# A change to a kernel

A Trainium2 kernel in Tile. Each change is traced through the code before it is run; then its result is given, and at the end why.

## The inputs

From the reference program:

~~~python
D_MODEL = 1024
BATCH = 1
SEQ = 256
DEPTH = 1
D_MIX = D_MODEL
D_MLSTM = D_MIX // 2
D_DIFF = D_MIX - D_MLSTM
ML_HEADS = 4
ML_HD = D_MLSTM // ML_HEADS
CONV_W = 4
CHUNK = 128
DA_HEADS = 4
DA_VD = D_DIFF // DA_HEADS
DA_QD = DA_VD // 2
Q_BLOCK = 128
REL_BUCKETS = 32
REL_MAX_DIST = 128
N_GROUPS = 4
EXP_PER_GROUP = 8
N_EXPERTS = N_GROUPS * EXP_PER_GROUP
TOP_K_FINE = 2
D_FF_EXP = 512
EPS = 1e-6
SUBLN_EPS = 1e-5
IN_COLS = 3 * D_MLSTM + 3 * D_DIFF
kernel_name = 'hybrid_mlstm_diffattn_hmoe'
_drawn_inputs = setup_inputs
def setup_inputs(seed: int = 0) -> dict:
    key = jax.random.key(seed)
    ks = jax.random.split(key, 32)
    f32 = jnp.float32
    def nrm(k, shape, sc):
        return jax.random.normal(k, shape, f32) * sc
    L = DEPTH
    b_i = nrm(ks[7], (L, ML_HEADS), 0.1)
    b_f = jnp.linspace(3.0, 6.0, ML_HEADS, dtype=f32)[None, :] + nrm(ks[8], (L, ML_HEADS), 0.01)
    return {
        'x': nrm(ks[0], (BATCH, SEQ, D_MODEL), 1.0),
        'w_in': nrm(ks[1], (L, D_MODEL, IN_COLS), D_MODEL ** -0.5),
        'conv_w': nrm(ks[2], (L, CONV_W, D_MLSTM), CONV_W ** -0.5),
        'conv_b': nrm(ks[3], (L, D_MLSTM), 0.01),
        'w_mq': nrm(ks[4], (L, ML_HEADS, ML_HD, ML_HD), ML_HD ** -0.5),
        'w_mk': nrm(ks[5], (L, ML_HEADS, ML_HD, ML_HD), ML_HD ** -0.5),
        'w_mgate': nrm(ks[6], (L, 3 * D_MLSTM, 2 * ML_HEADS), 0.1 * (3 * D_MLSTM) ** -0.5),
        'b_mgate': jnp.concatenate([b_i, b_f], axis=-1),
        'm_norm_g': 1.0 + nrm(ks[9], (L, D_MLSTM), 0.02),
        'm_skip': 1.0 + nrm(ks[10], (L, D_MLSTM), 0.02),
        'lambda_qk': nrm(ks[11], (L, 4, DA_QD), 0.1),
        'da_norm_g': 1.0 + nrm(ks[12], (L, DA_VD), 0.02),
        'rel_bias': nrm(ks[13], (REL_BUCKETS, DA_HEADS), 0.2),
        'w_out': nrm(ks[14], (L, D_MIX, D_MODEL), D_MIX ** -0.5),
        'norm1_g': 1.0 + nrm(ks[15], (L, D_MODEL), 0.02),
        'norm2_g': 1.0 + nrm(ks[16], (L, D_MODEL), 0.02),
        'w_rg': nrm(ks[17], (L, D_MODEL, N_GROUPS), D_MODEL ** -0.5),
        'b_rg': nrm(ks[18], (L, N_GROUPS), 0.01),
        'w_re': nrm(ks[19], (L, D_MODEL, N_GROUPS, EXP_PER_GROUP), D_MODEL ** -0.5),
        'b_re': nrm(ks[20], (L, N_GROUPS, EXP_PER_GROUP), 0.01),
        'w_eg': nrm(ks[21], (L, N_EXPERTS, D_MODEL, D_FF_EXP), D_MODEL ** -0.5),
        'w_eu': nrm(ks[22], (L, N_EXPERTS, D_MODEL, D_FF_EXP), D_MODEL ** -0.5),
        'w_ed': nrm(ks[23], (L, N_EXPERTS, D_FF_EXP, D_MODEL), D_FF_EXP ** -0.5),
        'normf_g': 1.0 + nrm(ks[24], (D_MODEL,), 0.02),
    }
def setup_inputs(seed=0):
    import zlib
    import numpy as np
    out = dict(_drawn_inputs(seed))
    spreads = {}
    factors = {'conv_b': 3.477,
     'm_norm_g': 13.716,
     'm_skip': 27.27,
     'da_norm_g': 11.427,
     'b_rg': 15.374,
     'b_re': 20.548,
     'normf_g': 8.111,
     'norm2_g': 5.242}
    for name, (base, spread) in spreads.items():
        noise = np.random.default_rng([zlib.crc32(name.encode()), seed]).standard_normal(out[name].shape)
        drawn = base * np.exp(spread * noise) if base else spread * noise
        out[name] = __import__('jax').numpy.asarray(drawn.astype(out[name].dtype))
    for name, factor in factors.items():
        out[name] = (out[name] * factor).astype(out[name].dtype)
    return out
~~~

## The kernel

This version passes the check below. Parts that the changes do not touch are left out, as marked.

~~~python
import math
from contextlib import ExitStack, nullcontext
import numpy as np
import concourse.bass as bass
import concourse.tile as tile
from concourse import mybir
from concourse._compat import with_exitstack
F32 = mybir.dt.float32
BF16 = mybir.dt.bfloat16
F32R = mybir.dt.float32r
I32 = mybir.dt.int32
U32 = mybir.dt.uint32
AF = mybir.ActivationFunctionType
OP = mybir.AluOpType
AX = mybir.AxisListType
P = 128
S = 256
NT = 2
D = 1024
KD = 8
H = 4
NE = 32
NR = 40
NG = 4
EPG = 8
FF = 512
CAP = 64
NEG = -1.0e30
BIG = 1.0e4
EPS = 1e-6
SUB_EPS = 1e-5
LAM_INIT = 0.2
SET_EXP_LN = "natural_log_exp_and_others"
NWA, NWB, NWZ = 6, 11, 6
NPJ = 4
NST = 4
NWARM, NW1, NW2, NW3, NW5 = 9, 2, 10, 4, (8, 4, 4, 3)
NL = 3
A_ID, A_COL, A_N = 0, 128, 128 + 53
R_CW, R_CB, R_MN, R_MS, R_DA, R_N1, R_N2, R_NF = 0, 16, 20, 24, 28, 29, 37, 45
B_IO, B_N2, B_CAP, B_KM, B_KC, B_KEEP = 0, 64, 72, 104, 136, 176
B_TRI, B_ONE, B_IG, B_WR, B_RB, B_N = 176, 304, 432, 464, 784, 824
N_FIX, N_PAIRED = 4, 12
M_WQ, M_WK, M_WG, M_SEL, M_BG, M_BKT, M_REL, M_LAM, M_MASK, M_N = 0, 512, 1024, 1408, 1444, 1445, 1829, 1833, 2089, 2345
def packed(i):
    p = np.arange(P)
    a = np.zeros((P, A_N), np.float32)
    a[:, A_ID:A_ID + P] = np.eye(P)
    c = a[:, A_COL:]
    c[:, R_CW:R_CW + 16] = i["conv_w"].reshape(16, P).T
    for r, name, n in ((R_CB, "conv_b", 4), (R_MN, "m_norm_g", 4), (R_MS, "m_skip", 4), (R_DA, "da_norm_g", 1),
                       (R_N1, "norm1_g", 8), (R_N2, "norm2_g", 8),
                       (R_NF, "normf_g", 8)):
        c[:, r:r + n] = i[name].reshape(n, P).T
    b = np.zeros((P, B_N), np.float32)
    b[:, B_TRI:B_TRI + P] = p[:, None] < p[None, :]
    b[:, B_ONE:B_ONE + P] = 1.0
    b[:, B_IO:B_IO + CAP] = np.arange(CAP)
    b[:, B_IG:B_IG + NE] = np.arange(NE) // EPG
    wr = b[:, B_WR:B_WR + KD * NR].reshape(P, KD, NR)
    wr[:, :, :NG] = i["w_rg"].reshape(KD, P, NG).transpose(1, 0, 2)
    wr[:, :, 8:] = i["w_re"].reshape(KD, P, NE).transpose(1, 0, 2)
    b[:, B_RB:B_RB + NG] = i["b_rg"].reshape(1, NG)
    b[:, B_RB + NG:B_RB + 8] = NEG
    b[:, B_RB + 8:B_RB + NR] = i["b_re"].reshape(1, NE)
    b[:, B_N2:B_N2 + KD] = i["norm2_g"].reshape(P, KD)
    e = np.arange(NE)
    b[:, B_CAP:B_CAP + NE] = np.where(e < N_PAIRED, 0, -CAP // 2)
    km, kc = np.where(e < N_FIX, 0, NE), np.where(e < N_FIX, 1e6 - e, NE - 1 - e)
    b[:, B_KM:B_KM + NE], b[:, B_KC:B_KC + NE] = km, kc
    for r in range(2):
        b[r * NE:(r + 1) * NE, B_KC + NE:B_KC + NE + 4] = np.stack([km, kc, e, 0 * e + r * NE], 1)
    m = np.zeros((P, M_N), np.float32)
    m[:, M_MASK:M_MASK + P] = np.where(p[:, None] <= p[None, :], 0.0, NEG)
    m[:, M_WQ:M_WQ + H * P] = i["w_mq"].reshape(H, P, P).transpose(1, 0, 2).reshape(P, H * P)
    m[:, M_WK:M_WK + H * P] = i["w_mk"].reshape(H, P, P).transpose(1, 0, 2).reshape(P, H * P)
    m[:, M_WG:M_WG + 12 * 32].reshape(P, 12, 32)[:, :, :8] = i["w_mgate"].reshape(12, P, 8).transpose(1, 0, 2)
    for j in range(8):
        m[j::32, M_SEL + (j if j < 4 else 28 + j)] = 1.0
    m[0:4, M_BG], m[32:36, M_BG] = i["b_mgate"].reshape(8)[0:4], i["b_mgate"].reshape(8)[4:8]
    n = 255 - np.arange(384)
    nn = np.maximum(n, 0)
    large = 16 + (np.log(np.maximum(nn, 1).astype(np.float32) / np.float32(16))
                  / np.float32(math.log(8.0)) * np.float32(16)).astype(np.int32)
    bkt = np.where(nn < 16, nn, np.minimum(large, 31))
    for j in range(384):
        m[bkt[j] if n[j] >= 0 else 32, M_BKT + j] = 8.0 if n[j] >= 0 else NEG
    m[:32, M_REL:M_REL + H] = i["rel_bias"]
    m[32, M_REL:M_REL + H] = 1.0
    m[:, M_LAM:M_LAM + 256] = i["lambda_qk"].reshape(1, 256)
    return {"pack_a": a, "pack_b": b, "pack_m": m}
@with_exitstack
def kernel_body(ctx: ExitStack, tc: tile.TileContext,
                       x, w_in, w_out, w_eg, w_eu, w_ed, pack_a, pack_b, pack_m, out, dbg=None):
    nc = tc.nc
    V, A, G, T, SY = nc.vector, nc.scalar, nc.gpsimd, nc.tensor, nc.sync
    PS = bass.MemoryType.PSUM
    def dap(t, off, ap):
        return bass.AP(tensor=t.tensor, offset=t.offset + off, ap=ap)
    cp = ctx.enter_context(tc.tile_pool(name="cp", bufs=1, side="left"))
    wa = ctx.enter_context(tc.tile_pool(name="wa", bufs=NWA, side="left"))
    dr = ctx.enter_context(tc.tile_pool(name="dr", bufs=1, space=bass.MemoryType.DRAM))
    bx = ExitStack()
    p1, p2, p3, p4 = (bx.enter_context(tc.tile_pool(name=f"p{i}", bufs=1, side="left")) for i in range(1, 5))
    bj, bz = ExitStack(), ExitStack()
    psj = bj.enter_context(tc.tile_pool(name="psj", bufs=1, space=PS, side="left"))
    px = bz.enter_context(tc.tile_pool(name="px", bufs=1, side="right"))
    pc = bz.enter_context(tc.tile_pool(name="pc", bufs=1, side="right"))
    pz = bz.enter_context(tc.tile_pool(name="pz", bufs=1, side="right"))
    py = bz.enter_context(tc.tile_pool(name="py", bufs=1, side="right"))
    ps = bz.enter_context(tc.tile_pool(name="ps", bufs=1, space=PS, side="right"))
    A.preload_act_table_set(SET_EXP_LN)
    warm = cp.tile([P, P], BF16, name="warm")
    V.memset(warm, 1.0)
    ca = cp.tile([P, A_N], F32, name="ca")
    cb = cp.tile([P, B_KEEP], F32, name="cb")
    R1 = py.tile([P, S], F32, name="R1")
    cr = py.tile([P, B_N - B_KEEP], F32, name="cr")
    cm = p1.tile([P, M_MASK], F32, name="cm")
    mask = p2.tile([P, S], F32, name="mask")
    xs = p4.tile([P, NT, D], F32, name="xs")
    A.dma_start(ca, pack_a)
    ident = ca[:, A_ID:A_ID + P]
    one = cr[:, B_ONE - B_KEEP:B_ONE - B_KEEP + P]
    iota = cb[:, B_IO:B_IO + CAP]
    def col(i):
        return ca[:, A_COL + i:A_COL + i + 1]
    def pj():
        return psj.tile([P, 512], F32, name="pj", tag="pj", bufs=NPJ)
    def pm():
        return ps.tile([P, 512], F32, name="pm", tag="pm", bufs=8 - NPJ)
    def t4(shape, dt=F32, name="t4"):
        return p1.tile(shape, dt, name=name, tag="t4", bufs=2)
    behind = [None, None]
    def rstd_of(ss, n, scale, eps, tag="rs"):
        v, r, y = (cp.tile([P, n], F32, name=tag + c, tag=tag + c, bufs=2 if tag == "rs" else 1) for c in "vry")
        o = cp.tile([P, n], F32, name=tag + "o", tag=tag + "o", bufs=6 if tag == "rs" else 1)
        behind[1] = V.tensor_scalar(v, ss, scale, eps, op0=OP.mult, op1=OP.add)
        A.activation(r, v, AF.Ln)
        behind[0] = A.activation(r, r, AF.Exp, scale=-0.5)
        V.scalar_tensor_tensor(y, r, -1.0, r, op0=OP.mult, op1=OP.mult)
        V.tensor_scalar(r, r, 0.5, None, op0=OP.mult)
        V.tensor_tensor(y, y, v, op=OP.mult)
        V.scalar_tensor_tensor(o, y, 3.0, r, op0=OP.add, op1=OP.mult)
        return o
    def row_of(c, r):
        p_ = pm()
        for t in range(NT):
            T.matmul(p_[:, t * P:(t + 1) * P], c[:, t:t + 1].to_broadcast([P, P]), ident, start=True, stop=True)
        V.tensor_copy(r, p_[:, :S])
        return r
    def w_half():
        return wa.tile([P, 4, 512], F32, name="w", tag="w")
    def keep_warm(n, pw, after=None):
        wide = warm[:, None, :].to_broadcast([P, 4, P])
        for _ in range(n):
            if after is None:
                T.matmul(pw, warm, wide, start=True, stop=True)
            else:
                with tc.issue_after(after.ins):
                    after = T.matmul(pw, warm, wide, start=True, stop=True)
    keep_warm(NWARM, pm())
    NIN = 3 * D
    blocks = {}
    def load_x(k):
        SY.dma_start(xs[:, :, k * P:(k + 2) * P], dap(x, k * P, [[D, P], [P * D, NT], [1, 2 * P]]))
    def load_block(c0, pieces=((4,), (4,))):
        hs = []
        for hf in range(2):
            w = w_half()
            i = 0
            for n in pieces[hf]:
                if c0 == 0 and i % 2 == 0:
                    load_x(4 * hf + i)
                SY.dma_start(w[:, i:i + n], dap(w_in, (4 * hf + i) * P * NIN + c0, [[NIN, P], [P * NIN, n], [1, 512]]))
                i += n
            hs.append(w)
        blocks[c0] = hs
# ... lines 179 to 184 left out
    hH = p3.tile([P, KD, S], F32R, name="hH")
    hL = p3.tile([P, KD, S], F32R, name="hL")
    ss1 = p4.tile([P, NT], F32, name="ss1")
    def two(k):
        return [(pz, px)[k % 2].tile([P, 512], F32R, name=n, tag=n, bufs=NST // 2) for n in ("wh", "wl")]
    def split(raw, to):
        wh, wl = to
        with tc.high_priority():
            A.activation(wh, raw, AF.Copy)
            V.tensor_tensor(wl, raw, wh.bitcast(F32), op=OP.subtract)
        return wh, wl
    def x_T(k2):
        pt = pm()
        for t in range(NT):
            for j in range(2):
                k = 2 * k2 + j
                T.transpose(pt[:, j * S + t * P:j * S + (t + 1) * P], xs[:, t, k * P:(k + 1) * P], ident)
        for j in range(2):
            k = 2 * k2 + j
            A.activation(hH[:, k], pt[:, j * S:(j + 1) * S], AF.Copy, scale=col(R_N1 + k))
            V.scalar_tensor_tensor(hL[:, k], pt[:, j * S:(j + 1) * S], col(R_N1 + k), hH[:, k].bitcast(F32),
                                   op0=OP.mult, op1=OP.subtract)
    def proj_T(c0, behind={}):
        o = [pj() for _ in range(2)]
        for k2 in range(4):
            if c0 == 0:
                x_T(k2)
            for k in (2 * k2, 2 * k2 + 1):
                wh, wl = split(blocks[c0][k // 4][:, k % 4], two(k))
                with tc.issue_after(behind[k].ins) if k in behind else nullcontext():
                    for m in range(4):
                        om = o[m // 2][:, (m % 2) * S:(m % 2 + 1) * S]
# ... lines 217 to 222 left out
    def proj_tok(c0):
        o = [pj() for _ in range(NT)]
        for k in range(KD):
            wh, wl = split(blocks[c0][k // 4][:, k % 4], two(k))
            for t in range(NT):
                ts = slice(t * P, (t + 1) * P)
                T.matmul(o[t], hH[:, k, ts], wh, start=(k == 0), stop=False)
                T.matmul(o[t], hL[:, k, ts], wh, start=False, stop=False)
                T.matmul(o[t], hH[:, k, ts], wl, start=False, stop=(k == KD - 1))
        return o
    cpad = t4([P, H, S + 3], name="cpad")
    V.memset(cpad[:, :, 0:3], 0.0)
    cT = pc.tile([P, H, S], F32, name="cT")
# ... lines 236 to 238 left out
        A.activation(t4([P, D], name="sq"), xs[:, t], AF.Square, accum_out=ss1[:, t:t + 1])
    r1 = rstd_of(ss1, NT, 1.0 / D, EPS)
    row_of(r1, R1)
    with tc.high_priority():
        pt = pm()
        T.matmul(pt[:H, :384], cm[:33, M_REL:M_REL + H], cm[:33, M_BKT:M_BKT + 384], start=True, stop=True)
        brow = p1.tile([H, 384], F32, name="brow")
        V.tensor_copy(brow, pt[:H, :384])
        bdr = dr.tile([H, P, 384], F32, name="bdr")
        SY.dma_start(bdr, brow[:, None, :].to_broadcast([H, P, 384]))
        bt = p2.tile([P, H, S], F32, name="bt")
        SY.dma_start(bt, bass.AP(tensor=bdr.tensor, offset=bdr.offset + 127, ap=[[383, P], [P * 384, H], [1, S]]))
# ... lines 251 to 264 left out
    ld = p4.tile([P, 2], F32, name="ld")
    lp = p1.tile([P, 2, 64], F32, name="lp")
# ... lines 267 to 269 left out
    nlam = p4.tile([P, 1], F32, name="nlam")
    V.tensor_tensor(nlam, ld[:, 1:2], ld[:, 0:1], op=OP.subtract)
    V.tensor_scalar(nlam, nlam, -LAM_INIT, None, op0=OP.add)
    va = p2.tile([P, NT, H, P + 1], F32, name="va")
# ... lines 274 to 278 left out
    qk = p2.tile([P, H, 2, S], F32, name="qk")
    qT, kT = qk[:, :, 0], qk[:, :, 1]
    for h in range(H):
        pq = pm()
        T.matmul(pq[:, :S], cm[:, M_WQ + h * P:M_WQ + (h + 1) * P], cT[:, h], start=True, stop=True)
        T.matmul(pq[:, S:], cm[:, M_WK + h * P:M_WK + (h + 1) * P], cT[:, h], start=True, stop=True)
        (V.tensor_copy if h % 2 else A.copy)(qk[:, h], pq.rearrange("p (i s) -> p i s", i=2))
    vT = t4([P, H, S], name="vT")
    for h2 in range(2):
# ... lines 288 to 298 left out
    gp = p1.tile([P, S], F32, name="gp")
# ... lines 300 to 302 left out
    def gt(name):
        return p1.tile([4, S], F32, name=name)
    gi, gf, ga, bb, mm = (gt(n) for n in ("gi", "gf", "ga", "bb", "mm"))
    lf, ones_r = ga, one[:4, 0:1].to_broadcast([4, S])
    nm = p1.tile([4, S], F32, name="nm")
    nmH, nmL = (p2.tile([4, S], F32R, name=n) for n in ("nmH", "nmL"))
    id4 = p2.tile([4, 4], F32R, name="id4")
    A.copy(id4, ident[:4, :4])
    A.activation(gi, pg[0:4, :S], AF.Identity, bias=cm[0:4, M_BG:M_BG + 1])
    A.activation(gf, pg[32:36, :S], AF.Identity, bias=cm[32:36, M_BG:M_BG + 1])
    A.activation(ga, gf, AF.Abs)
    A.activation(ga, ga, AF.Exp, scale=-1.0)
    A.activation(ga, ga, AF.Ln, bias=1.0)
    V.scalar_tensor_tensor(lf, gf, 0.0, ga, op0=OP.min, op1=OP.subtract)
    aa = p1.tile([4, 2, S], F32, name="aa")
# ... lines 318 to 328 left out
    ac = p4.tile([P, 2, NT, H], F32, name="ac")
    V.tensor_copy(ac, pt[:, :16].rearrange("p (i t h) -> p i t h", i=2, t=NT))
    enm = p4.tile([P, NT, H], F32, name="enm")
    A.activation(enm, ac[:, 1], AF.Exp, scale=-1.0)
    qdT = p2.tile([P, H, S], F32, name="qdT")
    kdT = p2.tile([P, H, S], F32, name="kdT")
# ... lines 335 to 340 left out
    for h in range(H):
        V.tensor_tensor(kdT[:, h], o[h], R1, op=OP.mult)
    Es, pe = [], None
    for h in range(H):
        pM = pm()
        for n in (nmH, nmL):
            with nullcontext() if pe is None else tc.issue_after(pe.ins):
                pe = T.matmul(pM[:, :S], id4[:, h:h + 1].to_broadcast([4, P]), n, start=(n is nmH), stop=(n is nmL))
        E = p2.tile([P, S + P], F32, name="E", tag="E", bufs=H)
        V.scalar_tensor_tensor(E[:, :S], pM[:, :S], ac[:, 0, 0, h:h + 1], mask, op0=OP.add, op1=OP.add)
# ... lines 351 to 353 left out
    vd = p3.tile([P, NT, 512], F32, name="vd")
# ... lines 355 to 363 left out
    hn = py.tile([P, NT, H, P + 1], F32, name="hn", tag="hn")
    st6 = p4.tile([P, H, NT, 6], F32, name="st6")
    mv = p4.tile([P, H, NT, 2], F32, name="mv")
    r_h = p4.tile([P, H, NT], F32, name="r_h")
    v_h = p4.tile([P, H, NT], F32, name="v_h")
    yH = pz.tile([P, KD, S], F32R, name="yH")
    yL = pz.tile([P, KD, S], F32R, name="yL")
    tq = (slice(0, P), slice(P, P + S))
    mx = p4.tile([P, H, 2, NT], F32, name="mx")
    sm_ = p4.tile([P, H, 2, NT], F32, name="sm_")
    sr = p4.tile([P, H, 2, NT], F32, name="sr")
    ls = []
    for h in range(H):
        l = p4.tile([P, 2, S + P], F32, name="l", tag="l", bufs=H)
# ... lines 378 to 399 left out
    sd = p4.tile([P, H, NT], F32, name="sd")
    pos, po_ends = [], []
    for h in range(H):
# ... lines 403 to 415 left out
        for t in range(NT):
            A.activation(p4.tile([P, P], F32, name="sq2", tag="sq2", bufs=2), po[:, t * P:(t + 1) * P], AF.Square,
# ... lines 418 to 423 left out
    for h in range(H):
        W = Es[h]
# ... lines 426 to 428 left out
        T.matmul(pv[:, 1], W[:, S:], va[:, 1, h], start=False, stop=True)
        (V.tensor_copy if h % 2 else A.copy)(hn[:, :, h], pv)
        for t in range(NT):
            V.bn_stats(st6[:, h, t], hn[:, t, h, :P])
# ... lines 433 to 444 left out
    def attended(h2):
        hs = slice(2 * h2, 2 * h2 + 2)
        V.tensor_tensor(sd[:, hs], sd[:, hs], sr[:, hs, 0], op=OP.mult)
        V.tensor_tensor(sd[:, hs], sd[:, hs], sr[:, hs, 0], op=OP.mult)
        r_d = rstd_of(sd[:, hs].rearrange("p h t -> p (h t)"), 2 * NT, 1.0 / P, SUB_EPS)
        r_v = r_d.rearrange("p (h t) -> p h t", h=2)
        V.tensor_tensor(r_v, r_v, sr[:, hs, 0], op=OP.mult)
        for h in (2 * h2, 2 * h2 + 1):
            yd[h] = ls[h][:, 0, :S]
            for t in range(NT):
                V.tensor_scalar(yd[h][:, t * P:(t + 1) * P], pos[h][:, t * P:(t + 1) * P],
                                r_d[:, 2 * (h % 2) + t:2 * (h % 2) + t + 1], 1.0 - LAM_INIT, op0=OP.mult, op1=OP.mult)
    def turned(h2):
        pt = pm()
        for h in (2 * h2, 2 * h2 + 1):
            q = (h % 2) * S
            for t in range(NT):
                T.transpose(pt[:, q + t * P:q + (t + 1) * P], yd[h][:, t * P:(t + 1) * P], ident)
        hs = slice(H + 2 * h2, H + 2 * h2 + 2)
        pt = pt.rearrange("p (h s) -> p h s", h=2)
        A.activation(yH[:, hs], pt, AF.Copy, scale=col(R_DA))
        V.scalar_tensor_tensor(yL[:, hs], pt, col(R_DA), yH[:, hs].bitcast(F32), op0=OP.mult, op1=OP.subtract)
# ... lines 467 to 482 left out
    zs = pc.tile([P, H, S], F32, name="zs")
# ... lines 484 to 490 left out
    for h in range(H):
        tm = py.tile([P, S], F32, name="tm", tag="tm", bufs=2)
# ... lines 493 to 496 left out
    pacc = ctx.enter_context(tc.tile_pool(name="pacc", bufs=1, space=PS, side="left", reuse_waits="tile"))
    acc = [[pacc.tile([P, 512], F32, name=f"acc{j}{t}") for t in range(NT)] for j in range(2)]
# ... lines 499 to 502 left out
    wbs = [ctx.enter_context(tc.tile_pool(name=f"wb{i}", bufs=1, side="left", reuse_waits="tile"))
           for i in range(NWB)]
    xc = ctx.enter_context(tc.tile_pool(name="xc", bufs=1, side="left", reuse_waits="tile"))
    ss2 = py.tile([P, NT, 4], F32, name="ss2")
    trib = py.tile([P, P], BF16, name="trib")
    V.tensor_copy(trib, cr[:, B_TRI - B_KEEP:B_ONE - B_KEEP])
    px1 = bz.enter_context(tc.tile_pool(name="px1", bufs=1, side="right", reuse_waits="tile"))
    x1c = xc.tile([P, NT, KD, P], F32, name="x1c")
    wr = cr[:, B_WR - B_KEEP:B_RB - B_KEEP].rearrange("p (k n) -> p k n", k=KD)
    wrg = py.tile([P, KD, NR], F32, name="wrg")
    V.tensor_tensor(wrg, wr, ca[:, A_COL + R_N2:A_COL + R_N2 + KD, None].to_broadcast([P, KD, NR]), op=OP.mult)
    pl, pw = pm(), pm()
    def keep_x1(j, after):
        with tc.issue_after(after.ins):
            for t in range(NT):
                A.copy(x1c[:, t, :, j * 64:(j + 1) * 64],
                       acc[j][t].rearrange("p (q k) -> p k q", k=KD))
    cols = ((0, 512), (512, 256), (768, 256))
    for b, (c0, nc_) in enumerate(cols):
# ... lines 522 to 533 left out
        for i in range(c0 // 256, (c0 + nc_) // 256):
            last = i == 3
            po = [acc[j][t][:, i % 2 * 256:(i % 2 + 1) * 256] for t in range(NT)]
            x1 = px1.tile([P, NT, 256], F32, name="x1", tag="x1", bufs=2)
            for t in range(NT):
                (A.copy if t else V.tensor_copy)(x1[:, t], po[t])
            for t in range(NT):
                sq = py.tile([P, 256], BF16, name="tm", tag="tm", bufs=2)
# ... lines 542 to 546 left out
            if i == 0:
                xT2 = py.tile([P, 2, 2, S], F32, name="x1T", tag="hn")
            x1T = xT2[:, i % 2]
            for m in range(2):
# ... lines 551 to 553 left out
                for t in range(NT):
                    c = (m - first) * S + t * P
                    pe = T.transpose(pt[:, c:c + P], x1[:, t, m * P:(m + 1) * P], ident)
                if m == 1 or b:
                    ev = (A.copy if m else V.tensor_copy)(x1T[:, first:m + 1].rearrange("p j s -> p (j s)"),
                                                          pt[:, :(m + 1 - first) * S])
            if last:
                keep_warm(NW1, pw, pe)
            for t in range(NT):
                for m in range(2):
                    pe = T.matmul(pl[:, (2 * i + t) * NR:(2 * i + t + 1) * NR], x1T[:, m, t * P:(t + 1) * P],
                                  wrg[:, 2 * i + m], start=(m == 0), stop=(m == 1))
            pv = pl[:, 2 * i * NR:2 * (i + 1) * NR].rearrange("p (t n) -> p t n", t=NT)
            if i == 0:
                lg = py.tile([P, NT, NR], F32, name="lg")
# ... lines 569 to 571 left out
            if i == 1:
                keep_x1(0, ev)
    keep_warm(NW2, pw, pe)
    if dbg is not None:
        for j in range(2):
            for t in range(NT):
                SY.dma_start(dap(dbg, t * P * D + j * 512, [[D, P], [1, 512]]), x1[j][:, t])
    def sm(name, n, dt=F32, pool=py):
        return pool.tile([P, NT, n], dt, name=name)
    s2 = sm("s2", 1)
    V.tensor_reduce(s2, ss2, axis=AX.X, op=OP.add)
    r2 = rstd_of(s2.rearrange("p t o -> p (t o)"), NT, 1.0 / D, EPS)
    keep_x1(1, behind[0])
    for t in range(NT):
        V.scalar_tensor_tensor(lg[:, t], lg[:, t], r2[:, t:t + 1], cr[:, B_RB - B_KEEP:], op0=OP.mult, op1=OP.add)
    for t in range(NT):
        V.scalar_tensor_tensor(lg[:, t], pv[:, t], r2[:, t:t + 1], lg[:, t], op0=OP.mult, op1=OP.add)
    def top8(name, v):
        v8, i8 = sm(name + "v", 8), sm(name + "i", 8, U32)
        for t in range(NT):
            V.max(out=v8[:, t], in_=v[:, t])
        for t in range(NT):
            V.max_index(out=i8[:, t], in_max=v8[:, t], in_values=v[:, t])
        return v8, i8
# ... lines 596 to 598 left out
    le = sm("le", NE)
    V.tensor_tensor(le, cr[:, None, B_IG - B_KEEP:B_WR - B_KEEP].to_broadcast([P, NT, NE]), ig[:, :, 0:1].to_broadcast([P, NT, NE]),
                    op=OP.not_equal)
    V.scalar_tensor_tensor(le, le, NEG, lg[:, :, 8:], op0=OP.mult, op1=OP.add)
    v8, i8 = top8("e", le)
    oh2 = py.tile([P, NT, 2, NE], BF16, name="oh2")
    V.tensor_tensor(oh2, iota[:, None, None, :NE].to_broadcast([P, NT, 2, NE]),
                    i8[:, :, 0:2, None].to_broadcast([P, NT, 2, NE]), op=OP.is_equal)
    oh = sm("oh", NE, BF16, cp)
    pr_ = pm()
    for i in range(2):
        T.matmul(pr_[:, :NE], trib, oh2[:, 0, i], start=(i == 0), stop=(i == 1))
    for i in range(2):
        T.matmul(pr_[:, NE:2 * NE], warm, oh2[:, 0, i], start=(i == 0), stop=False)
    for i in range(2):
        pe = T.matmul(pr_[:, NE:2 * NE], trib, oh2[:, 1, i], start=False, stop=(i == 1))
    keep_warm(NW3, pw, pe)
    V.tensor_tensor(oh, oh2[:, :, 0], oh2[:, :, 1], op=OP.add)
    rk = sm("rk", NE)
    V.tensor_scalar(rk, oh, -BIG, BIG, op0=OP.mult, op1=OP.add)
    V.tensor_tensor(rk, rk, pr_[:, :2 * NE].rearrange("p (t e) -> p t e", t=NT), op=OP.add)
    eg, pgs, ew, w12, wt = sm("eg", NG), sm("pgs", 1), sm("ew", 1), sm("w12", 2), sm("wt", NE)
    V.tensor_tensor(eg, lgg, gm.to_broadcast([P, NT, NG]), op=OP.subtract)
    A.activation(eg, eg, AF.Exp)
    V.tensor_reduce(pgs, eg, axis=AX.X, op=OP.add)
    V.tensor_tensor(ew, v8[:, :, 1:2], v8[:, :, 0:1], op=OP.subtract)
    A.activation(ew, ew, AF.Exp)
    V.scalar_tensor_tensor(w12[:, :, 0:1], ew, 1.0, pgs, op0=OP.add, op1=OP.mult)
    V.reciprocal(w12[:, :, 0:1], w12[:, :, 0:1])
    V.tensor_tensor(w12[:, :, 1:2], w12[:, :, 0:1], ew, op=OP.mult)
    w2 = py.tile([P, NT, 2, NE], F32, name="w2")
    G.tensor_tensor(w2, oh2, w12[:, :, :, None].to_broadcast([P, NT, 2, NE]), op=OP.mult)
    G.tensor_tensor(wt, w2[:, :, 0], w2[:, :, 1], op=OP.add)
    X = cp.tile([P, NT, 2, NE], F32, name="X")
    rw = cp.tile([P, NT, N_FIX // 2, 3], F32, name="rw")
    V.tensor_copy(X[:, :, 0], rk)
    for t in range(NT):
        A.copy(rw[:, t, :, 0], r2[:, t:t + 1].to_broadcast([P, N_FIX // 2]))
        G.tensor_scalar(X[:, t, 1], wt[:, t], r2[:, t:t + 1], None, op0=OP.mult)
        G.tensor_copy(rw[:, t, :, 1:], X[:, t, 1, :N_FIX].rearrange("p (a e) -> p a e", e=2))
    bz.close()
    wzs = [ctx.enter_context(tc.tile_pool(name=f"wz{i}", bufs=1, side="right", reuse_waits="tile"))
           for i in range(NWZ - 1)]
    mp = ctx.enter_context(tc.tile_pool(name="mp", bufs=1, side="right", reuse_waits="tile"))
    psm = ctx.enter_context(tc.tile_pool(name="psm", bufs=4, space=PS, side="right", reuse_waits="tile"))
    def pmm():
        return psm.tile([P, 512], F32, name="pmm", tag="pmm", bufs=4)
    pgu = po2 = pmm
    wzs.append(ctx.enter_context(tc.tile_pool(name="wzl", bufs=1, side="right", reuse_waits="tile")))
    order = [wa] + wbs[:7] + [wa] + wbs[7:9] + [wa] + wbs[9:] + [wa] + wzs[:2] + [wa] * 2 + wzs[2:]
    count, loaded = [0], [None]
    pairs = [range(j, j + 2) for j in range(0, N_PAIRED, 2)]
    fours = [range(j, j + 4) for j in range(N_PAIRED, NE, 4)]
    groups, rest = pairs[:N_FIX // 2], pairs[N_FIX // 2:]
    for i, js in enumerate(fours):
        groups += [js] + rest[i:i + 1]
    LAST = len(groups) - 1
    assert sum(map(len, groups)) == NE and len(groups[LAST]) == 4
    def slot():
        w = order[count[0] % len(order)].tile([P, 4, 512], F32, name="w", tag="w")
        count[0] += 1
        return w.rearrange("p a b -> p (a b)")
    def load_w(src, rows, hf):
        w = [slot() for _ in rows]
        for i, v in enumerate(w):
            o = hf * 2048
            if isinstance(rows[i], int):
                r = dap(src, rows[i] * D * FF + o, [[4096, P], [1, 2048]])
            else:
                if isinstance(rows[i], bass.AP):
                    rows[i] = SY.value_load(rows[i], min_val=0, max_val=NE - 1)
                r = of_expert(src, rows[i])[:, o:o + 2048]
            loaded[0] = SY.dma_start(v, r)
        return w
    def load_by_columns(src, rows):
        w = [[slot() for _ in rows] for _ in range(2)]
        for hf, k0, k1, j in ((0, 0, 2, 0), (1, 0, 2, 0), (0, 0, 2, 1), (1, 0, 1, 1), (1, 1, 2, 1)):
            for v, e in zip(w[hf], rows):
                at = [a.rearrange("p (k c) -> p k c", k=2)[:, k0:k1, j * 512:(j + 1) * 512]
                      for a in (v, of_expert(src, e)[:, hf * 2048:(hf + 1) * 2048])]
                with tc.issue_after(loaded[0].ins):
                    loaded[0] = SY.dma_start(*at)
        return w
    def of_expert(src, e):
        return src.rearrange("o e d f -> (o e) (d f)")[bass.ds(e, 1)].rearrange("e (p n) -> (e p) n", p=P)
    def slots(n, G_, rw_):
        m = rw_.shape[2]
        pt = pmm()
        for t in range(NT):
            T.transpose(pt[:n, t * P:(t + 1) * P], G_[:, t], ident)
        for t in range(NT):
            T.matmul(pt[:n, S:S + m], G_[:, t], rw_[:, t], start=(t == 0), stop=(t == NT - 1))
        S_ = mp.tile([P, S], F32R, name="S_", tag="S_", bufs=2)
        rg = mp.tile([P, 2], F32, name="rg", tag="rg", bufs=2)
        V.tensor_copy(S_[:n], pt[:n, :S])
        V.tensor_copy(rg[:n], pt[:n, S:S + 2])
        for i in range(1, m - 1):
            c = slice(i * P // (m - 1), (i + 1) * P // (m - 1))
            V.tensor_copy(rg[c, 1:2], pt[c, S + 1 + i:S + 2 + i])
        return S_, rg[:, 1:2], rg[:, 0:1]
    def gather(n, G_, xg=None, per=4, ks=range(KD)):
        if xg is None:
            xg = mp.tile([P, KD, P], F32, name="xg", tag="xg", bufs=1)
        for k0 in ks[::per]:
            px_ = pmm()
            for i in range(per):
                for t in range(NT):
                    T.matmul(px_[:, i * P:i * P + n], x1c[:, t, k0 + i], G_[:, t], start=(t == 0), stop=(t == NT - 1))
            V.tensor_tensor(xg[:, k0:k0 + per, :n], px_.rearrange("p (k s) -> p k s", k=4)[:, :per, :n],
                            cb[:, B_N2 + k0:B_N2 + k0 + per, None].to_broadcast([P, per, n]), op=OP.mult)
        return xg
    def free(i):
        w = order[(count[0] + i) % len(order)].tile([P, 4, 512], F32, name="w", tag="w")
        return w.rearrange("p a b -> p (a b)")
    def hidden(n, sg_, pu_, gs, to=None):
        hid = mp.tile([P, 512], F32R, name="oH", tag="oH", bufs=1).bitcast(F32).rearrange("p (k s) -> p k s", k=4)
        V.scalar_tensor_tensor(hid[:n], sg_[:n].rearrange("p (q k) -> p k q", k=4), gs[:n, :1],
                               pu_[:n].rearrange("p (q k) -> p k q", k=4), op0=OP.mult, op1=OP.mult)
        pt = pmm()
        for k in range(4):
            T.transpose(pt[:, k * P:k * P + n], hid[:n, k], ident[:n, :n])
        hT = mp.tile([P, 512], F32R, name="oL", tag="oL", bufs=1).bitcast(F32) if to is None else to
        hT = hT.rearrange("p (k s) -> p k s", k=4)
        A.copy(hT[:, :, :n], pt.rearrange("p (k s) -> p k s", k=4)[:, :, :n])
        return hT
    def halves(n, oj):
        oH = mp.tile([P, 512], F32R, name="oH", tag="oH", bufs=1)
        oL = mp.tile([P, 512], F32R, name="oL", tag="oL", bufs=1)
        A.copy(oH[:n], oj[:n])
        V.tensor_tensor(oL[:n], oj[:n], oH[:n].bitcast(F32), op=OP.subtract)
        return oH, oL
    def scatter(n, S_, oj, j, stop=False):
        for o_ in halves(n, oj):
            for t in range(NT):
                T.matmul(acc[j][t], S_[:n, t * P:(t + 1) * P], o_[:n], start=False, stop=stop, skip_group_check=True)
    def one_hot(js):
        n, cap = len(js), P // len(js)
        r = (X if js[0] < N_FIX else Xs)[:, :, 0, js[0]:js[0] + n, None]
        Gm = mp.tile([P, NT, n, cap], F32, name="Gm", tag="Gm", bufs=1)
        V.tensor_tensor(Gm, iota[:, None, None, :cap].to_broadcast([P, NT, n, cap]),
                        r.to_broadcast([P, NT, n, cap]), op=OP.is_equal)
        return Gm
    def prep(g):
        js = groups[g]
        Gm = one_hot(js).rearrange("p t e c -> p t (e c)")
        if js[0] < N_FIX:
            r = rw[:, :, js[0] // 2]
        elif js[0] < N_PAIRED:
            r = rw2[:, :, (js[0] - N_FIX) // 2]
        else:
            r = rw4[:, :, (js[0] - N_PAIRED) // 4]
        return gather(P, Gm), *slots(P, Gm, r)
    def load(g):
        ws = {}
        src = {"g": w_eg, "u": w_eu, "d": w_ed}
        js = groups[g]
        rows = list(js) if js[0] < N_FIX else [permi[0:1, j:j + 1] for j in js]
        for n_, hf in [(n_, hf) for hf in range(2) for n_ in "gu"] + [("d", 0), ("d", 1)] if g == 0 else \
                [(n_, hf) for n_ in "gud" for hf in range(2)]:
            if g < LAST or n_ != "d":
                for i, w in enumerate(load_w(src[n_], rows, hf)):
                    ws[n_, i, hf] = w
        if g == LAST:
            for hf, w_ in enumerate(load_by_columns(w_ed, rows)):
                for i, w in enumerate(w_):
                    ws["d", i, hf] = w
        return ws
    up_end, down_end = [None], [None]
    def up(ws, n_, xg, p_=None, ks=range(KD)):
        if p_ is None:
            p_ = pgu()
        n = len(ws) // 6
        cap = P // n
        for k in ks:
            for i in range(n):
                k4 = k % 4
                up_end[0] = T.matmul(p_[i * cap:(i + 1) * cap], xg[:, k, i * cap:(i + 1) * cap],
                         ws[n_, i, k // 4][:, k4 * FF:(k4 + 1) * FF], start=(k == 0), stop=(k == KD - 1))
        return p_
    def gate(ws, xg, rs, sg_=None, p_=None):
        if sg_ is None:
            sg_ = mp.tile([P, FF], F32R, name="oL", tag="oL", bufs=1).bitcast(F32)
        A.activation(sg_, up(ws, "g", xg) if p_ is None else p_, AF.Silu, scale=rs[:, :1])
        return sg_
    def down(ws, hT, ojs, ks=range(4), js=range(2)):
        n = len(ws) // 6
        cap = P // n
        for k in ks:
            for j in js:
                for i in range(n):
                    c0 = (k % 2) * D + j * 512
                    down_end[0] = T.matmul(ojs[j][i * cap:(i + 1) * cap], hT[:, k, i * cap:(i + 1) * cap],
                             ws["d", i, k // 2][:, c0:c0 + 512], start=(k == 0), stop=(k == 3))
        return ojs
    Xs = mp.tile([P, NT, 2, NE], F32, name="Xs")
    rw2 = mp.tile([P, NT, (N_PAIRED - N_FIX) // 2, 3], F32, name="rw2")
    rw4 = mp.tile([P, NT, (NE - N_PAIRED) // 4, 5], F32, name="rw4")
    permf = mp.tile([P, NE], F32, name="permf")
    permi = mp.tile([P, NE], I32, name="permi")
    ext = mp.tile([P, NE], F32, name="ext")
    beg = mp.tile([P, NE], F32, name="beg")
    nov = mp.tile([P, 1], I32, name="nov")
    ctr = mp.tile([P, 1], F32, name="ctr")
    cnt = mp.tile([NE, 1], F32, name="cnt")
    Pm = mp.tile([2 * NE, 2 * NE], F32, name="Pm")
    def by_load():
        E2 = 2 * NE
        km, kc = cb[:NE, B_KM:B_KM + NE], cb[:NE, B_KC:B_KC + NE]
        kmc, kcc, ec, half = (cb[:E2, B_KC + NE + i:B_KC + NE + i + 1] for i in range(4))
        pc = pmm()
        for t in range(NT):
            T.matmul(pc[:NE, :NE], warm[:, :NE], oh[:, t], start=(t == 0), stop=(t == NT - 1))
        for t in range(NT):
            T.matmul(pc[:NE, NE:NE + 1], oh[:, t], warm[:, 0:1], start=(t == 0), stop=(t == NT - 1))
        yield
        room = mp.tile([P, 512], F32R, name="oH", tag="oH", bufs=1).bitcast(F32)[:E2]
        key, kcol, pos = room[:NE, :NE], room[:NE, NE:NE + 1], room[:, NE + 1:NE + 2]
        bef, Pe = room[:NE, E2:E2 + NE].bitcast(BF16).rearrange("p (a e) -> p a e", a=2), room[:NE, 2 * E2:2 * E2 + NE // 2].bitcast(BF16)
        V.tensor_scalar(kcol, pc[:NE, NE:NE + 1], kmc[:NE], kcc[:NE], op0=OP.mult, op1=OP.add)
        V.tensor_tensor(key, pc[:NE, :NE], km, op=OP.mult)
        V.tensor_tensor(key, key, kc, op=OP.add)
        V.tensor_scalar(bef, key[:, None, :].to_broadcast([NE, 2, NE]), kcol, None, op0=OP.is_lt)
        V.tensor_copy(cnt, pc[:NE, NE:NE + 1])
        yield T.matmul(pc[:E2, E2:E2 + 1], bef.rearrange("p a e -> p (a e)"), warm[:NE, 0:1], start=True, stop=True)
        V.tensor_tensor(pos, pc[:E2, E2:E2 + 1], half, op=OP.add)
        V.tensor_scalar(Pm, iota[:E2, :E2], pos, None, op0=OP.is_equal)
        V.tensor_scalar(Pe, Pm[:NE, :NE], ec[:NE], None, op0=OP.mult)
        pe = T.matmul(pc[:, 3 * NE:4 * NE], warm[:NE], Pe, start=True, stop=True)
        V.tensor_copy(permi, pc[:, 3 * NE:4 * NE])
        V.tensor_copy(permf, pc[:, 3 * NE:4 * NE])
        yield pe
    def in_order():
        E2 = 2 * NE
        XT = mp.tile([P, 512], F32R, name="oH", tag="oH", bufs=1).bitcast(F32)[:E2, :S]
        pt = pmm()
        for t in range(NT):
            T.transpose(pt[:E2, t * P:(t + 1) * P], X[:, t].rearrange("p a e -> p (a e)"), ident)
        V.tensor_copy(XT, pt[:E2, :S])
        px_ = pmm()
        for t in range(NT):
            T.matmul(px_[:, t * E2:(t + 1) * E2], XT[:, t * P:(t + 1) * P], Pm, start=True, stop=True)
        V.tensor_copy(Xs, px_[:, :NT * E2].rearrange("p (t a e) -> p t a e", t=NT, a=2))
        for t in range(NT):
            A.copy(rw2[:, t, :, 0], r2[:, t:t + 1].to_broadcast([P, (N_PAIRED - N_FIX) // 2]))
            A.copy(rw4[:, t, :, 0], r2[:, t:t + 1].to_broadcast([P, (NE - N_PAIRED) // 4]))
        V.tensor_copy(rw2[:, :, :, 1:], Xs[:, :, 1, N_FIX:N_PAIRED].rearrange("p t (a e) -> p t a e", e=2))
        V.tensor_copy(rw4[:, :, :, 1:], Xs[:, :, 1, N_PAIRED:].rearrange("p t (a e) -> p t a e", e=4))
        T.matmul(px_[:, 2 * E2:2 * E2 + NE], cnt.to_broadcast([NE, P]), Pm[:NE, :NE], start=True, stop=True)
        more = mp.tile([P, NT, 2, CAP], F32, name="Gm", tag="Gm", bufs=1)
        tmp, over = more[:, 0, 0, :NE], more[:, 0, 1, :NE]
        V.tensor_tensor(over, px_[:, 2 * E2:2 * E2 + NE], cb[:, B_CAP:B_CAP + NE], op=OP.subtract)
        V.tensor_scalar(ext, over, float(CAP), None, op0=OP.is_gt)
        for j in range(2, S // CAP + 1):
            V.scalar_tensor_tensor(ext, over, float(j * CAP), ext, op0=OP.is_gt, op1=OP.add)
        V.tensor_scalar(tmp, ext, 0.0, 1.0, op0=OP.mult, op1=OP.add)
        V.tensor_tensor_scan(beg, tmp, ext, initial=0.0, op0=OP.mult, op1=OP.add)
        V.tensor_copy(nov, beg[:, NE - 1:NE])
        V.tensor_tensor(beg, beg, ext, op=OP.subtract)
        V.memset(ctr, 0.0)
    ws = load(0)
    with tc.high_priority():
        Gm = one_hot(groups[0]).rearrange("p t e c -> p t (e c)")
    xg = gather(P, Gm, None, 2, range(4))
    positions = by_load()
    next(positions)
    p_0 = {"g": up(ws, "g", xg, None, range(2))}
    with tc.issue_after(up_end[0].ins):
        pe = next(positions)
    with tc.issue_after(pe.ins):
        up(ws, "g", xg, p_0["g"], range(2, 4))
    with tc.issue_after(up_end[0].ins):
        pe = next(positions)
    with tc.issue_after(pe.ins):
        p_0["u"] = up(ws, "u", xg, None, range(4))
    with tc.issue_after(up_end[0].ins):
        gather(P, Gm, xg, 2, range(4, KD))
    for n_ in "gu":
        up(ws, n_, xg, p_0[n_], range(4, KD))
    pre = xg, *slots(P, Gm, rw[:, :, 0])
    for pr in range(LAST):
        xg, S_, gs, rs = pre
        sg_ = gate(ws, xg, rs, None, None if pr else p_0["g"])
        pu_ = up(ws, "u", xg) if pr else p_0["u"]
        pre = prep(pr + 1)
        hT = hidden(P, sg_, pu_, gs)
        if pr == 0:
            in_order()
        ws_n = load(pr + 1)
        for j, oj in enumerate(down(ws, hT, [po2(), po2()])):
            scatter(P, S_, oj, j)
        ws = ws_n
    xg_l, S_l, gs_l, rs_l = pre
    room = free(0)
    sg_l = gate(ws, xg_l, rs_l, room[:, :FF])
    wx_free = [free(i) for i in range(1, 7)]
    pu_l = up(ws, "u", xg_l)
    nfb, zt, jk, hT_l = (free(i) for i in range(7, 11))
    hT_l = hidden(P, sg_l, pu_l, gs_l, hT_l[:, :512])
    for j in range(2):
        p_ = pmm()
        for k in range(4):
            T.matmul(p_[:, k * P:(k + 1) * P], col(R_NF + 4 * j + k).to_broadcast([P, P]), ident, start=True, stop=True)
        A.copy(nfb[:, j * 512:(j + 1) * 512], p_)
    tc.keep_in_program_order(A.preload_act_table_set(SET_EXP_LN))
    n_ov = nc.values_load(nov[0:1, 0:1], min_val=0, max_val=2 * S // (CAP // 2 + 1))
    with tc.If(n_ov > 0):
        with tc.For_i(0, n_ov, 1):
            tm = mp.tile([P, NT, 2, CAP], F32, name="Gm", tag="Gm", bufs=1)
            bx_, dl, se = tm[:, :, 0, :NE], tm[:, 0, 1, :NE], tm[:, 1, 1, :NE]
            V.tensor_scalar(dl, beg, -1.0, ctr[:, :1], op0=OP.mult, op1=OP.add)
            V.tensor_scalar(ctr, ctr, 1.0, None, op0=OP.add)
            V.tensor_tensor(se, dl, ext, op=OP.is_lt)
            V.scalar_tensor_tensor(se, dl, 0.0, se, op0=OP.is_ge, op1=OP.mult)
            jj = mp.tile([P, 3], F32, name="jj")
            ei = mp.tile([P, 1], I32, name="ei")
# ... lines 914 to 917 left out
            V.tensor_copy(ei, jj[:, 1:2])
            V.tensor_tensor(dl, se, cb[:, B_CAP:B_CAP + NE], op=OP.mult)
            V.tensor_reduce(jj[:, 2:3], dl, axis=AX.X, op=OP.add)
            V.tensor_scalar(jj[:, 0:1], jj[:, 0:1], float(CAP), jj[:, 2:3], op0=OP.mult, op1=OP.add)
            cr = mp.tile([P, NT, 1], F32, name="cr")
            cw = mp.tile([P, NT, 2], F32, name="cw")
            seb = se[:, None, :].to_broadcast([P, NT, NE])
            V.tensor_tensor(bx_, Xs[:, :, 0], seb, op=OP.mult)
            V.tensor_reduce(cr, bx_, axis=AX.X, op=OP.add)
            V.tensor_scalar(cr, cr, jj[:, 0:1], None, op0=OP.subtract)
            V.tensor_tensor(bx_, Xs[:, :, 1], seb, op=OP.mult)
            V.tensor_reduce(cw[:, :, 1:2], bx_, axis=AX.X, op=OP.add)
            V.tensor_copy(cw[:, :, 0:1], r2[:, :, None])
            eid = SY.value_load(ei[0:1, 0:1], min_val=0, max_val=NE - 1)
            wx = {}
# ... lines 933 to 937 left out
            Gm = mp.tile([P, NT, 2, CAP], F32, name="Gm", tag="Gm", bufs=1)[:, :, 0]
            V.tensor_tensor(Gm, iota[:, None, :].to_broadcast([P, NT, CAP]), cr.to_broadcast([P, NT, CAP]), op=OP.is_equal)
            xg = gather(CAP, Gm, room[:, FF:FF + KD * P].rearrange("p (k s) -> p k s", k=KD))
            S_, gs, rs = slots(CAP, Gm, cw)
            pg_, pu_ = pgu(), pgu()
            for n_, p_ in (("g", pg_), ("u", pu_)):
                for k in range(KD):
                    k4 = k % 4
                    T.matmul(p_[:CAP], xg[:, k, :CAP], wx[n_, k // 4][:, k4 * FF:(k4 + 1) * FF],
                             start=(k == 0), stop=(k == KD - 1))
            sg_ = mp.tile([P, 512], F32R, name="oL", tag="oL", bufs=1).bitcast(F32)
            nr = mp.tile([P, 1], F32, name="nr")
            V.tensor_scalar(nr[:CAP], rs[:CAP], -1.0, None, op0=OP.mult)
            A.activation(sg_[:CAP], pg_[:CAP], AF.Exp, scale=nr[:CAP, :1])
            A.activation(sg_[:CAP], sg_[:CAP], AF.Ln, bias=1.0)
            A.activation(sg_[:CAP], sg_[:CAP], AF.Exp, scale=-1.0)
            V.scalar_tensor_tensor(sg_[:CAP], pg_[:CAP], rs[:CAP, :1], sg_[:CAP], op0=OP.mult, op1=OP.mult)
            hT = hidden(CAP, sg_, pu_, gs)
            for j in range(2):
                oj = po2()
                for k in range(4):
                    c0 = (k % 2) * D + j * 512
                    T.matmul(oj[:CAP], hT[:, k, :CAP], wx["d", k // 2][:, c0:c0 + 512], start=(k == 0), stop=(k == 3))
                scatter(CAP, S_, oj, j)
    ss = mp.tile([P, NT, 2], F32, name="ss")
    zt = [zt[:, t * D:(t + 1) * D] for t in range(NT)]
# ... lines 964 to 967 left out
    def square(j, t):
        sq = mp.tile([P, KD, P], F32, name="xg", tag="xg", bufs=1).rearrange("p k s -> p (k s)")[:, :FF]
        A.activation(sq, acc[j][t], AF.Square, accum_out=ss[:, t, j:j + 1])
    def gain(j, t):
        js = slice(j * 512, (j + 1) * 512)
        V.tensor_tensor(zt[t][:, js], acc[j][t], nfb[:, js], op=OP.mult)
    def rms(t):
        V.tensor_tensor(ss[:, t, 0:1], ss[:, t, 0:1], ss[:, t, 1:2], op=OP.add)
        return rstd_of(ss[:, t, 0:1], 1, 1.0 / D, EPS)
    def scale(t, i, E, rf):
        z = zt[t][:, i * 512:(i + 1) * 512]
        if E is A:
            A.activation(z, z, AF.Copy, scale=rf)
        elif i and t:
            V.scalar_tensor_tensor(z, acc[i][t], rf, nfb[:, i * 512:(i + 1) * 512], op0=OP.mult, op1=OP.mult)
        else:
            V.tensor_scalar(z, z, rf, None, op0=OP.mult)
        (A if E is A else SY).dma_start(dap(out, t * P * D + i * 512, [[D, P], [1, 512]]), z)
    last_end = [up_end[0]]
    def last_down(j, pieces):
        end = None
        for ks, n in pieces:
            with tc.issue_after((end or last_end[0]).ins):
                down(ws, hT_l, oj, ks, (j,))
                end = down_end[0]
            if n:
                keep_warm(n, warm_to, end)
        A.copy(oH[j], oj[j])
        V.tensor_tensor(oL[j], oj[j], oH[j].bitcast(F32), op=OP.subtract)
        for o_ in (oH, oL):
# ... lines 998 to 1007 left out
    rf = rms(0)
    with tc.issue_after(behind[1].ins):
        gain(1, 0)
    square(1, 1)
# ... lines 1012 to 1016 left out
_BIG = ["x", "w_in", "w_out", "w_eg", "w_eu", "w_ed"]
_OUTS = [((1, 256, 1024), 'float32')]
def laid_out(inputs):
    i = {n: np.ascontiguousarray(a) for n, a in inputs.items()}
    return {**{n: i[n] for n in _BIG}, **packed(i)}
def kernel(**inputs):
# ... lines 1023 to 1026 left out
    for name, a in laid_out(inputs).items():
        arrays[f"in_{name}_dram"] = a
        args.append(nc.dram_tensor(f"in_{name}_dram", a.shape, mybir.dt.from_np(a.dtype), kind="ExternalInput").ap())
    for i, (shape, dtype) in enumerate(_OUTS):
        args.append(nc.dram_tensor(f"out_{i}_dram", shape, mybir.dt.from_np(np.dtype(dtype)),
                                   kind="ExternalOutput").ap())
    with tile.TileContext(nc, schedule_with_timeline_sim=True) as tc:
        kernel_body(tc, *args)
    r = _run(nc, [arrays], core_ids=[0])
    return r.results[0]["out_0_dram"]
~~~

## The check

Each version is built for the chip and then run in the instruction-level simulator with its race detector on. The run must end, and the outputs must be finite and agree with the reference within bounds. A version can fail by a data race, a semaphore race, a deadlock, NaN or inf, wrong values, a read of memory that it has not written, or a refusal by the build. The simulator fills memory that was never written with NaN and refuses most reads of bytes that still belong to an earlier tile. Tile gives a tile its slot at its first write; tiles of one tag take their slots in the order in which the code first writes them, while other ready work may be reordered; a deadlock over slots is found when the kernel is built. The race detector takes semaphore waits and drains, with what follows from them, as order. Queue order serves between TensorE's matmuls and transposes, except in the row-tile case below; on another engine it does not order a compute instruction's write after an earlier compute instruction's read, whatever the distance. It also counts as data races, when nothing orders them, two engines on one PSUM bank and 32-partition quadrant, reads included; two matmuls from different row tiles of one tiling mode into one bank and quadrant; and two Pool instructions in which different Q7 cores both read or both write the same 16 partitions, the cores being counted from each operand's start partition. A wait on an engine's compute instruction covers its earlier compute instructions. Most reads of SBUF or PSUM bytes last written under another tensor's name are refused, padding included.

## Change 1, to the kernel above

~~~diff
--- before.py
+++ after.py
@@ -65,7 +65,7 @@
     b[:, B_RB + 8:B_RB + NR] = i["b_re"].reshape(1, NE)
     b[:, B_N2:B_N2 + KD] = i["norm2_g"].reshape(P, KD)
     e = np.arange(NE)
-    b[:, B_CAP:B_CAP + NE] = np.where(e < N_PAIRED, 0, -CAP // 2)
+    b[:, B_CAP:B_CAP + NE] = np.where((e >= N_FIX) & (e < N_PAIRED), 0, -CAP // 2)
     km, kc = np.where(e < N_FIX, 0, NE), np.where(e < N_FIX, 1e6 - e, NE - 1 - e)
     b[:, B_KM:B_KM + NE], b[:, B_KC:B_KC + NE] = km, kc
     for r in range(2):
@@ -630,12 +630,12 @@
     G.tensor_tensor(w2, oh2, w12[:, :, :, None].to_broadcast([P, NT, 2, NE]), op=OP.mult)
     G.tensor_tensor(wt, w2[:, :, 0], w2[:, :, 1], op=OP.add)
     X = cp.tile([P, NT, 2, NE], F32, name="X")
-    rw = cp.tile([P, NT, N_FIX // 2, 3], F32, name="rw")
+    rw = cp.tile([P, NT, N_FIX + 1], F32, name="rw")
     V.tensor_copy(X[:, :, 0], rk)
     for t in range(NT):
-        A.copy(rw[:, t, :, 0], r2[:, t:t + 1].to_broadcast([P, N_FIX // 2]))
+        A.copy(rw[:, t, 0:1], r2[:, t:t + 1])
         G.tensor_scalar(X[:, t, 1], wt[:, t], r2[:, t:t + 1], None, op0=OP.mult)
-        G.tensor_copy(rw[:, t, :, 1:], X[:, t, 1, :N_FIX].rearrange("p (a e) -> p a e", e=2))
+        G.tensor_copy(rw[:, t, 1:], X[:, t, 1, :N_FIX])
     bz.close()
     wzs = [ctx.enter_context(tc.tile_pool(name=f"wz{i}", bufs=1, side="right", reuse_waits="tile"))
            for i in range(NWZ - 1)]
@@ -647,11 +647,11 @@
     wzs.append(ctx.enter_context(tc.tile_pool(name="wzl", bufs=1, side="right", reuse_waits="tile")))
     order = [wa] + wbs[:7] + [wa] + wbs[7:9] + [wa] + wbs[9:] + [wa] + wzs[:2] + [wa] * 2 + wzs[2:]
     count, loaded = [0], [None]
-    pairs = [range(j, j + 2) for j in range(0, N_PAIRED, 2)]
+    pairs = [range(j, j + 2) for j in range(N_FIX, N_PAIRED, 2)]
     fours = [range(j, j + 4) for j in range(N_PAIRED, NE, 4)]
-    groups, rest = pairs[:N_FIX // 2], pairs[N_FIX // 2:]
+    groups = [range(N_FIX)]
     for i, js in enumerate(fours):
-        groups += [js] + rest[i:i + 1]
+        groups += pairs[i:i + 1] + [js]
     LAST = len(groups) - 1
     assert sum(map(len, groups)) == NE and len(groups[LAST]) == 4
     def slot():
@@ -742,7 +742,7 @@
         js = groups[g]
         Gm = one_hot(js).rearrange("p t e c -> p t (e c)")
         if js[0] < N_FIX:
-            r = rw[:, :, js[0] // 2]
+            r = rw
         elif js[0] < N_PAIRED:
             r = rw2[:, :, (js[0] - N_FIX) // 2]
         else:
@@ -858,23 +858,19 @@
     ws = load(0)
     with tc.high_priority():
         Gm = one_hot(groups[0]).rearrange("p t e c -> p t (e c)")
-    xg = gather(P, Gm, None, 2, range(4))
     positions = by_load()
     next(positions)
-    p_0 = {"g": up(ws, "g", xg, None, range(2))}
-    with tc.issue_after(up_end[0].ins):
-        pe = next(positions)
+    xg = gather(P, Gm, None, 2, range(2))
+    pe = next(positions)
     with tc.issue_after(pe.ins):
-        up(ws, "g", xg, p_0["g"], range(2, 4))
-    with tc.issue_after(up_end[0].ins):
-        pe = next(positions)
-    with tc.issue_after(pe.ins):
-        p_0["u"] = up(ws, "u", xg, None, range(4))
+        gather(P, Gm, xg, 2, range(2, 4))
+    next(positions)
+    p_0 = {"g": up(ws, "g", xg, None, range(4)), "u": up(ws, "u", xg, None, range(4))}
     with tc.issue_after(up_end[0].ins):
         gather(P, Gm, xg, 2, range(4, KD))
     for n_ in "gu":
         up(ws, n_, xg, p_0[n_], range(4, KD))
-    pre = xg, *slots(P, Gm, rw[:, :, 0])
+    pre = xg, *slots(P, Gm, rw)
     for pr in range(LAST):
         xg, S_, gs, rs = pre
         sg_ = gate(ws, xg, rs, None, None if pr else p_0["g"])
~~~

### Trace

**Step 1. The hunks in order.**
- Hunk 1: `cb[:, B_CAP:...]` now holds -32 for positions 0..3 too, 0 for 4..11, and -32 from 12.
- Hunk 2: `rw` goes from [P, 2, 2, 3] to [P, 2, 5], written by `A.copy` (column 0) and `G.tensor_copy` (columns 1..4).
- Hunk 3: `pairs` starts at expert 4, `groups` starts with `range(4)`, and pairs come before fours.
- Hunk 4: `prep` passes the whole `rw` for the fixed group.
- Hunk 5: the opening is reordered. `by_load` takes its `pmm` tile before `gather`, gathers are 0..1, 2..3 and 4..7, and `slots` gets the whole `rw`.

**Step 2. B_CAP.** `over` = count - B_CAP, and `ext` counts j with over > 64j. For a fixed expert at cap 32, a count of 33 gives over 65 and ext 1, and a count of 32 gives 64 and ext 0. The largest count, 256, gives 288 and ext 4, which covers 32 + 256 tokens. Fixed experts keep positions 0..3 through key 1e6 - e. The bound 2*256//33 = 15 still holds, as every extra pass needs at least 33 tokens for its expert. The arithmetic agrees with a four-expert group.

**Step 3. rw.** `rw[:, t, 0:1]` receives one column of `r2`, and `rw[:, t, 1:]` receives `X[:, t, 1, :4]`, four elements against four. GpSimd reads and writes SBUF only, and both operands start at partition 0, so the cores match. In `slots`, m = 5. `rg[:n]` takes columns S and S+1, then i = 1, 2, 3 give rows 32..63, 64..95 and 96..127 from columns S+2, S+3 and S+4. All five are written by the matmul into `pt[:n, S:S+m]`. Does `.shape[2]` exist on a bare tile? The call `slots(CAP, Gm, cw)` passes one, so the form is valid.

**Step 4. Group list.** The pairs are (4,5), (6,7), (8,9), (10,11), and the fours start at 12, 16, 20, 24, 28. The groups become [0-3], [4,5], [12-15], [6,7], [16-19], [8,9], [20-23], [10,11], [24-27], [28-31]. That is 4+8+20 = 32, LAST = 9, and the last length is 4, so the assertion holds.

**Step 5. Weight ring.** `order` has 1+7+1+2+1+2+1+2+2+4 = 23 entries. `load(0)` now asks for 24 tiles: g half 0 takes 0..3, u half 0 4..7, g half 1 8..11, u half 1 12..15, and d 16..23. Tile 23 goes to `wa`, whose six buffers are held by tiles 0, 8, 11, 14, 17 and 18. Can its DMA wait for ever? Tile 0 is last read by `up(ws, "g", xg, None, range(4))`, which needs tiles 0..3 and gathered rows, none of them behind tile 23 on the Sync queue. It is released, so there is no cycle. At the end, tiles 168..191 form group 9 and 144..167 group 8. Group 9's loads of tiles 168..190 wait for `up` and `down` of group 8, which need only group 8's own loads; tile 191 follows tile 168 and waits for group 9's own `up` of the gate weights, which does not need tile 191. The total stays 192, so `free(i)` starts at the same index.

**Step 6. Opening, PSUM.** The `pmm` tag has four buffers. First written are `pc`, one gather tile, and a second gather tile. `pc` is released by the `permi` and `permf` copies. Then come p_0 g, p_0 u, two gather tiles and the `slots` tile. At most `pc`, g, u and one gather-type tile need to be live at once, so progress does not need a fifth. `up` with n = 4 writes 32-partition pieces, each with `start` at k = 0. The Trainium skill's page on PSUM clears bits per bank and quadrant, so four starts in four quadrants leave one another alone.

**Step 7. Opening, data.** `one_hot(range(4))` has n = 4 and cap = 32, and reads `X[:, :, 0, 0:4]`, written by `V.tensor_copy(X[:, :, 0], rk)`. Gather pieces 0..1, 2..3, 4..5 and 6..7 cover all eight k before the `up` that reads each. `positions` is advanced three times, to the last `yield pe`, so `permi`, `permf`, `cnt` and `Pm` are written. This part closes.

**Step 8. The first trip of the loop, pr = 0.** The calls stand in this order:
- `pre = prep(pr + 1)`
- `hT = hidden(P, sg_, pu_, gs)`
- `if pr == 0: in_order()`

What does `prep(1)` read? `js = groups[1]` is now range(4, 6), so `js[0]` = 4 is not below N_FIX = 4. `one_hot` selects `(X if js[0] < N_FIX else Xs)`, which is `Xs`, and reads `Xs[:, :, 0, 4:6]`. `prep` then takes `r = rw2[:, :, 0]`, which `slots` multiplies.

**Step 9. Who writes `Xs` and `rw2`?** `Xs = mp.tile(...)` and `rw2 = mp.tile(...)` only name the tiles. The only printed writes are `V.tensor_copy(Xs, px_[...])`, `A.copy(rw2[:, t, :, 0], ...)` and `V.tensor_copy(rw2[:, :, :, 1:], ...)`, all inside `in_order`. Its only call comes after `prep(1)` in trip 0. The opening advances `by_load`, which writes `Pm` but neither of these. Before the change, groups[1] was range(2, 4), which took `X` and `rw`, so the late call sufficed.

**Step 10. Can scheduling repair it?** Dependencies follow the order in which accesses are traced. A read traced before the write is ordered before it, as write after read. Reordering of ready work therefore cannot place `in_order`'s write ahead. The `is_equal` of `prep(1)` takes `Xs` bytes that no instruction of this kernel has written under that name. The bytes are NaN filled or belong to an earlier right-side tile, and both are refused reads. This holds on every schedule, for any input.

**Step 11. Remaining places.** `load(1)` follows `in_order` and reads `permi`, written in the opening, so it is fine. From pr = 1 on, `Xs`, `rw2` and `rw4` are written before `prep(2)`. Lines 914 to 917 and 933 to 937, and part of `last_down`, are left out. They lie after the failing read.

**Step 12. Weighing.** The new group shapes, overflow counts, ring and PSUM order all hold. The fault is `prep(1)` reading `Xs`, then `rw2`, before `in_order()` writes them. A slot is given only at the first write, so the builder might stop on such a tile as a stall, but what the code shows is a read of unwritten memory. The forecast is that this read, in `one_hot` of group 1, fails first.

Verdict before the run: it reads memory that it has not written, or goes out of bounds (chance of passing: 3 in 100).

### Result

The version read memory that it had not written, or went out of bounds.

~~~text
RuntimeError: Attempt to read data for sbuf tensor Xs_1864 (id: 265) accessed memory that's potentially conflicting with
  - R1_98 (line 117, id: 9)
~~~

## Trying a fix

Steps 8 and 9 found it: Xs_1864 is the `Xs` that `prep(1)` reads before `in_order()` writes it, over bytes of R1_98 from line 117. The new `groups` list set it off. `in_order()` must precede `prep(1)`, which supplies `rw2` as well.

~~~diff
--- before.py
+++ after.py
@@ -876,8 +876,8 @@
         sg_ = gate(ws, xg, rs, None, None if pr else p_0["g"])
         pu_ = up(ws, "u", xg) if pr else p_0["u"]
+        if pr == 0:
+            in_order()
         pre = prep(pr + 1)
         hT = hidden(P, sg_, pu_, gs)
-        if pr == 0:
-            in_order()
         ws_n = load(pr + 1)
         for j, oj in enumerate(down(ws, hT, [po2(), po2()])):
~~~

`Xs` and `rw2` are now written before `prep(1)` reads them, and `X`, `Pm` and `cnt` are ready. The risk is slots: `oH` goes from `room` to `XT` to `hid`, `Gm` passes through `more`, and `pmm` serves two more tiles while `p_0["u"]` is live. Each new tile is emptied without waiting for `hidden`, so no cycle shows. Faults after the old stop, including the overflow loop with left-out lines, keep some doubt. Chance of passing: 86 in 100.

The patched version passed the check.

The run confirms that calling `in_order()` before `prep(1)` ends the refused read, and the patched version passes in the simulator, though it was not run on a chip. The patch cures the fault and keeps every part of the change. It changes the order of tiles in `pmm` and in two one-slot buffers: `hid` of group 0 now follows `XT` in the one `oH` buffer, where it used to come first, and the `Gm` of group 1 now follows `more` in the one `Gm` buffer. No other place needs mending.

## Why change 1 failed

The deciding rule comes from the check: most reads of bytes that still belong to an earlier tile are refused. Tile takes its dependencies from the order of the code, so a write traced later does not supply a read traced before it. Before the change the second group was still fixed, and its sources were written before `bz.close()`, so the late call did no harm.

On a chip, by the code, group 1 would build its one-hot matrix and row weights from stale bytes, so its gathered tokens and their weights could not be relied on (not run).

The trace in hindsight. Steps 8 and 9 decided it, and both hold. Step 10 rightly rejected rescheduling as a rescue. The result settles the doubt in step 12 whether the builder would stop on a tile read before its first write: it did not, and the simulator refused the read. Of the two byte sources left open in step 10, an earlier right-side tile was the one met. The overflow arithmetic, the `rw` layout, the group list, the ring and the opening of steps 2 to 7 stand unchanged in the patched version, which passed. Step 11 set the left-out lines aside and did not rest on them.

To carry over. When a change shortens or reorders a list of work that is prefetched one item ahead, recompute which source the first prefetched item selects, and check that the call that fills this source stands before the prefetch.
